# A change to a kernel

A Trainium2 kernel in Tile for eight cores. Each change is traced through the code before it is run; then its result is given, and at the end why.

## The inputs

From the reference program:

~~~python
D_MODEL = 1024
BATCH = 1
SEQ = 512
DEPTH = 1
N_META = 16
D_FF = 2816
RET_HEADS = 4
RET_DK = 256
RET_DV = 512
RET_CHUNK = 128
ATT_HEADS = 8
ATT_DH = 128
IDX_HEADS = 8
IDX_DH = 64
TOPK_MAX = 256
DSA_QBLOCK = 32
ROPE_THETA = 10000.0
EPS = 1e-6
RET_QK = RET_HEADS * RET_DK
RET_V = RET_HEADS * RET_DV
ATT_W = ATT_HEADS * ATT_DH
IDX_Q = IDX_HEADS * IDX_DH
IN_SPLITS = (RET_QK, RET_QK, RET_V, RET_V, ATT_W, ATT_W, ATT_W, IDX_Q, IDX_DH, IDX_HEADS, D_MODEL, D_MODEL)
D_IN = sum(IN_SPLITS)
kernel_name = 'hybrid_retention_dsa_macaron'
_drawn_inputs = setup_float32
def setup_float32(seed: int = 0) -> dict:
    key = jax.random.key(0)
    ks = jax.random.split(key, 16)
    f32 = jnp.float32
    def dense(k, fan_in, fan_out):
        return jax.random.normal(k, (DEPTH, fan_in, fan_out), f32) * fan_in ** -0.5
    def gain(k, shape):
        return 1.0 + 0.02 * jax.random.normal(k, shape, f32)
    return {
        'x': jax.random.normal(ks[0], (BATCH, SEQ, D_MODEL), f32),
        'meta_tokens': jax.random.normal(ks[1], (N_META, D_MODEL), f32),
        'ffn1_norm': gain(ks[2], (DEPTH, D_MODEL)),
        'ffn1_w_gate': dense(ks[3], D_MODEL, D_FF),
        'ffn1_w_up': dense(ks[4], D_MODEL, D_FF),
        'ffn1_w_down': dense(ks[5], D_FF, D_MODEL),
        'mix_norm': gain(ks[6], (DEPTH, D_MODEL)),
        'w_in': dense(ks[7], D_MODEL, D_IN),
        'w_ret_out': dense(ks[8], RET_V, D_MODEL),
        'w_att_out': dense(ks[9], ATT_W, D_MODEL),
        'w_mix_out': dense(ks[10], D_MODEL, D_MODEL),
        'ffn2_norm': gain(ks[11], (DEPTH, D_MODEL)),
        'ffn2_w_gate': dense(ks[12], D_MODEL, D_FF),
        'ffn2_w_up': dense(ks[13], D_MODEL, D_FF),
        'ffn2_w_down': dense(ks[14], D_FF, D_MODEL),
        'final_norm': gain(ks[15], (D_MODEL,)),
    }
def setup_float32(seed=0):
    import zlib
    import numpy as np
    out = dict(_drawn_inputs(seed))
    spreads = {}
    factors = {'ffn1_norm': 5.001, 'mix_norm': 3.563, 'ffn2_norm': 7.467, 'final_norm': 2.86}
    for name, (base, spread) in spreads.items():
        noise = np.random.default_rng([zlib.crc32(name.encode()), seed]).standard_normal(out[name].shape)
        drawn = base * np.exp(spread * noise) if base else spread * noise
        out[name] = __import__('jax').numpy.asarray(drawn.astype(out[name].dtype))
    for name, factor in factors.items():
        out[name] = (out[name] * factor).astype(out[name].dtype)
    return out
def setup_inputs():
    return {k: jnp.asarray(v).astype(jnp.bfloat16) for k, v in setup_float32(0).items()}
~~~

## The kernel

This version passes the check below. Parts that the changes do not touch are left out, as marked.

~~~python
import ml_dtypes
import numpy as np
import concourse.bass as bass
from concourse import mybir
from concourse.kernels.custom_comms import mesh
from concourse.kernels.custom_comms.operand import DstId, remote_transfer
from concourse.libnrt import PhysicalAddress, get_dma_mask_from_physical, logical_to_physical_core_id
BF = mybir.dt.bfloat16
HF = mybir.dt.float16
F32 = mybir.dt.float32
ALU = mybir.AluOpType
ACTF = mybir.ActivationFunctionType
AX = mybir.AxisListType
N_META = 16
SEQ = 512
T = SEQ + N_META
EPS = 1e-6
NEG = -1e30
HALVES = ((0, 256), (256, 272))
NT = (32, 34)
O_RQ, O_RK, O_RV, O_RG = 0, 1024, 2048, 4096
O_AQ, O_AK, O_AV = 6144, 7168, 8192
O_IQ, O_IK, O_IW, O_GR, O_GA = 9216, 9728, 9792, 9800, 10824
def input_shard_spec():
    c = ("core_a", "core_b", "hbm")
    return {
        "ffn1_w_gate": (None, None, c),
        "ffn1_w_up": (None, None, c),
        "ffn1_w_down": (None, c, None),
        "ffn2_w_gate": (None, None, c),
        "ffn2_w_up": (None, None, c),
        "ffn2_w_down": (None, c, None),
        "w_ret_out": (None, c, None),
    }
def _tables():
# ... lines 36 to 39 left out
    def rope(d, reps, pp):
        f = (10000.0 ** (-np.arange(0, d, 2, dtype=np.float64) / d)).astype(np.float32)
        ang = (f[:, None] * pp.astype(np.float32)[None, :]).astype(np.float64)
        return np.stack([np.tile(np.cos(ang), (reps, 1)), np.tile(np.sin(ang), (reps, 1))], 1)
# ... lines 44 to 79 left out
def kernel(tc, ins, outs):
    nc = tc.nc
    groups = [list(range(8))]
    tabs = {k: nc.inline_tensor(np.ascontiguousarray(v), name="tab_" + k) for k, v in _tables().items()}
    pid = nc.sync.partition_id()
    pidv = nc.vector.partition_id()
    pidt = nc.tensor.partition_id()
    def xchg(out, in_, stream, rearrange=None, repeat=None, sizes=None):
        mesh.tile_mesh_einops_device(
            tc, out, in_, rearrange=rearrange, repeat=repeat, sizes=sizes, replica_groups=groups, stream=stream
        )
    def swap_pair(out, in_):
# ... lines 92 to 111 left out
    ):
        def acc(shape, dt=F32, name="acc"):
            return PS.tile(shape, dt, name=name, tag="acc")
        def aux(shape, dt=F32, name="aux"):
            return PX.tile(shape, dt, name=name, tag="aux")
        def tf(shape, name):
            return TM.tile(shape, F32, name=name, tag="f", bufs=4)
        def th(shape, name, dt=HF):
            return TM.tile(shape, dt, name=name, tag="h", bufs=8)
        gate = [None]
        def raw(i):
            return getattr(i, "ins", i)
        def after(inst):
            gate[0] = raw(inst)
        def load(out, in_, eng=None):
            d = (eng or nc.sync).dma_start(out=out, in_=in_)
            if gate[0] is not None:
                tc.add_manual_dep(
                    raw(d),
                    gate[0].name,
                    mybir.DependencyInfo(mybir.DependencyClass.Sync, mybir.DependencyReason.DATA),
                    reason="pace the loads",
                )
                gate[0] = None
            return d
        mm = nc.tensor.matmul
        TT = nc.vector.tensor_tensor
        act_fn = nc.scalar.activation
        def table(name):
            nc.scalar.preload_act_table_set(name)
        LNEXP, SILU, ARS = "natural_log_exp_and_others", "silu_and_others", "abs_reciprocal_sqrt_and_small"
        bigA = S.tile([128, 2, 8, T], BF, name="bigA", tag="A")
        xT, xsq = bigA[:, 0], bigA[:, 1]
        bigB = S.tile([128, 2, 8 * T], HF, name="bigB", tag="B")
        part1 = bigB[:, 1]
        bigC = S.tile([128, 2, 8 * T], HF, name="bigC", tag="C")
        rcv1, u1 = bigC[:, 0], bigC[:, 1]
        bigD = S.tile([128, 2, 8 * T], HF, name="bigD", tag="D")
        u2 = bigD[:, 0]
        wiq = bigD[:, 1, 0:4096].bitcast(BF).rearrange("p (k f) -> p k f", k=8)
        act1 = S.tile([128, 3 * T], HF, name="act1", tag="act")
        def region(ap, hf, k=8):
            lo, n = HALVES[hf]
            return ap[:, k * lo : k * (lo + n)]
        def half(ap, hf, k=8):
            return region(ap, hf, k).rearrange("p (k t) -> p k t", k=k)
        def blocks(ap, hf):
            return region(ap, hf).rearrange("p (R k t) -> p R k t", R=8, k=8)
        with tc.manual_schedule(engines={mybir.EngineType.PE, mybir.EngineType.Activation, mybir.EngineType.SP}):
            nrm = S.tile([32, 128], BF, name="nrm")
            nc.sync.dma_start(out=nrm[0:8, :], in_=ins["ffn1_norm"][0].rearrange("(k p) -> k p", p=128))
            trib = S.tile([128, 2, 128], BF, name="trib")
            nc.scalar.dma_start(out=trib[:], in_=tabs["trib"][:])
            wg1 = W.tile([128, 8, 352], BF, name="wg1", tag="wg")
            wu1 = W.tile([128, 8, 352], BF, name="wu1", tag="wu")
            wd1 = W.tile([128, 3, 1024], BF, name="wd1", tag="wd")
            wgr = ins["ffn1_w_gate"][0].rearrange("(k p) f -> p k f", p=128)
            wur = ins["ffn1_w_up"][0].rearrange("(k p) f -> p k f", p=128)
            def load_gu(kk, eng):
                load(wg1[:, 2 * kk : 2 * kk + 2, :], wgr[:, 2 * kk : 2 * kk + 2, :], eng)
                load(wu1[:, 2 * kk : 2 * kk + 2, :], wur[:, 2 * kk : 2 * kk + 2, :], eng)
            for kk in range(4):
                nc.sync.dma_start_transpose(
                    out=xT[:, 2 * kk : 2 * kk + 2, 0:SEQ], in_=ins["x"][0][:, 256 * kk : 256 * kk + 256]
                )
            nc.sync.dma_start_transpose(out=xT[:, :, SEQ:T], in_=ins["meta_tokens"][:, :])
            for kk in range(4):
                load_gu(kk, nc.sync if kk > 1 else nc.scalar)
            def load_down(wd, src):
                load(wd[:, 0:2, :], src[0:256, :].rearrange("(j p) d -> p j d", p=128))
                load(wd[32:128, 2, :], src[256:352, :])
            eyes = S.tile([128, 2, 128], HF, name="eyes")
            load(eyes[:], tabs["eyes"][:])
            for i, nm in enumerate(("mix_norm", "ffn2_norm", "final_norm")):
                v = ins[nm] if nm == "final_norm" else ins[nm][0]
                load(nrm[8 * i + 8 : 8 * i + 16, :], v.rearrange("(k p) -> k p", p=128))
            eye16, i4 = eyes[:, 0, :], eyes[:, 1, :]
            tri, eyeb = trib[:, 0, :], trib[:, 1, :]
            nc.gpsimd.memset(wd1[0:32, 2, :], 0.0)
            load_down(wd1, ins["ffn1_w_down"][0])
            win = ins["w_in"][0].rearrange("(k p) f -> p k f", p=128)
            def load_win(name, off, n, mul=None, div=1, tag=None):
                t = W.tile([128, 8, n], BF, name=name, tag=tag or name)
                idx = off if mul is None else (pid // div if div > 1 else pid) * mul + off
                load(t[:], win[:, :, bass.ds(idx, n)] if mul is not None else win[:, :, off : off + n])
                return t
            wik = W.tile([128, 8, 2, 64], BF, name="wik")
            load(wik[:, :, 0, :], win[:, :, O_IK : O_IK + 64])
            load(wik[:, :, 1, :], win[:, :, O_IK : O_IK + 64])
            rot = S.tile([128, 2, 128], HF, name="rot")
            load(rot[:], tabs["rot"][:])
            ctab = {
                "att": S.tile([128, 2, T], HF, name="c_att", tag="c_att"),
                "ret": S.tile([128, 2, T], BF, name="c_ret", tag="c_ret"),
            }
            cown = S.tile([128, 2, 64], HF, name="cown")
            load(cown[:], tabs["idx_own"][bass.ds(pid, 1)].rearrange("o p c t -> (o p) c t"))
            wak = load_win("wak", O_AK, 128, 128)
            load(ctab["att"][:], tabs["att"][:])
            wiw = load_win("wiw", O_IW, 8)
            load(wiq, win[:, :, O_IQ : O_IQ + 512])
            onesb = S.tile([128, 128], BF, name="onesb")
            nc.gpsimd.memset(onesb[:], 1.0)
            epst = S.tile([128, 1], F32, name="epst")
            nc.vector.memset(epst[:], EPS)
            gT = S.tile([128, 32], F32, name="gT")
            def gains(i):
                return gT[:, 8 * i : 8 * i + 8]
            def gain_b(i, n):
                return gains(i).unsqueeze(2).to_broadcast([128, 8, n])
            zb = S.tile([128, 512], BF, name="zb")
            nc.vector.memset(zb[:], 0.0)
            def warm(n):
                wps = aux([128, 512], name="warm")
                for _ in range(n):
                    mm(wps[:], lhsT=onesb[:], rhs=zb[:], start=True, stop=True, skip_group_check=True)
            pg = aux([128, 8], BF)
            nc.tensor.transpose(pg[:], nrm[0:8, :], eyeb[0:8, 0:8])
            warm(6)
            nc.vector.tensor_copy(out=gT[:, 0:8], in_=pg[:])
            def rsqrt_act(out, in_, scale):
                act_fn(out=out, in_=in_, func=ACTF.Abs_reciprocal_sqrt, scale=scale, bias=epst[0 : out.shape[0], :])
            table(ARS)
            u1b = half(u1, 1)
            for k in range(8):
                g = gT[:, k : k + 1]
                nc.vector.tensor_scalar(out=half(u1, 0)[:, k, :], in0=xT[:, k, 0:256], scalar1=g, scalar2=None, op0=ALU.mult)
                nc.vector.tensor_scalar(
                    out=u1b[:, k, :].rearrange("p (S t) -> p S t", S=8)[:, :, 0:32],
                    in0=xT[:, k, 256:512].rearrange("p (S t) -> p S t", S=8), scalar1=g, scalar2=None, op0=ALU.mult,
                )
                if k < 7:
                    act_fn(out=xsq[:, k, 0:SEQ], in_=xT[:, k, 0:SEQ], func=ACTF.Square)
                else:
                    TT(out=xsq[:, k, 0:SEQ], in0=xT[:, k, 0:SEQ], in1=xT[:, k, 0:SEQ], op=ALU.mult)
            act_fn(out=xsq[:, :, SEQ:T], in_=xT[:, :, SEQ:T], func=ACTF.Square)
            for j in range(2):
                TT(
                    out=u1b[:].rearrange("p k (S t) -> p k S t", S=8)[:, :, :, 32 + j],
                    in0=xT[:, :, SEQ:T].rearrange("p k (S t) -> p k S t", S=8)[:, :, :, j], in1=gain_b(0, 8), op=ALU.mult,
                )
            r1 = S.tile([128, T], HF, name="r1")
            r1b = r1[:, 256:T].rearrange("p (S t) -> p S t", S=8)
            ss1 = [aux([128, 272], name=f"ss1{hf}") for hf in range(2)]
            def ss_mm(k):
                for hf, (lo, n) in enumerate(HALVES):
                    mm(ss1[hf][:, 0:n], lhsT=onesb[:], rhs=xsq[:, k, lo : lo + n], start=k == 0, stop=k == 7)
            xown = S.tile([128, 8 * 66], BF, name="xown")
            xo = [xown[:, 0:256].rearrange("p (k t) -> p k t", k=8), xown[:, 256:528].rearrange("p (k t) -> p k t", k=8)]
            nc.vector.tensor_copy(out=xo[0], in_=xT[:, :, bass.ds(pidv * 32, 32)])
            nc.vector.tensor_copy(out=xo[1][:, :, 0:32], in_=xT[:, :, bass.ds(pidv * 32 + 256, 32)])
            nc.vector.tensor_copy(out=xo[1][:, :, 32:34], in_=xT[:, :, bass.ds(pidv * 2 + SEQ, 2)])
            fcols = ((0, 128), (128, 128), (224, 128))
            def gate_up(j, u, wg, wu, n, post, first=acc):
                f0, fn = fcols[j]
                pp = []
                for w in (wg, wu):
                    a = first([128, 272], name="gu")
                    first = acc
                    for k in range(8):
                        last = mm(a[:, 0:n], lhsT=w[:, k, f0 : f0 + fn], rhs=u(k), start=k == 0, stop=k == 7)
                    pp.append(a)
                post(pp[0][:, 0:n], pp[1][:, 0:n])
                return last
            def swiglu(g, u, dst, dt):
                s = th([128, 272], "gs", dt)
                n = g.shape[1]
                act_fn(out=s[:, 0:n], in_=g, func=ACTF.Silu)
                TT(out=dst, in0=s[:, 0:n], in1=u, op=ALU.mult)
            def swiglu1(g, u, dst, r):
                t, s = th([128, 272], "gr"), th([128, 272], "gs")
                n = g.shape[1]
                TT(out=t[:, 0:n], in0=g, in1=r, op=ALU.mult)
                act_fn(out=s[:, 0:n], in_=t[:, 0:n], func=ACTF.Silu)
                TT(out=s[:, 0:n], in0=s[:, 0:n], in1=r, op=ALU.mult)
                TT(out=dst, in0=s[:, 0:n], in1=u, op=ALU.mult)
            def down(ds, wd, act, dst, n, scale):
                for d in ds:
                    a = acc([128, 272], name="dn")
                    for j in range(3):
                        mm(a[:, 0:n], lhsT=wd[:, j, d * 128 : d * 128 + 128], rhs=act[:, j, :], start=j == 0, stop=j == 2)
                    src = a[:, 0:n].rearrange("p (S t) -> p S t", S=8)
                    if d % 2 == 0:
                        last = nc.scalar.mul(out=dst[:, :, d, :], in_=src, mul=scale)
                    else:
                        last = nc.vector.tensor_scalar(out=dst[:, :, d, :], in0=src, scalar1=scale, scalar2=None, op0=ALU.mult)
                return last
            def gu1(j, first=acc):
                dst = half(act1[:], 1, 3)[:, j, :]
                return gate_up(
                    j, lambda k: u1b[:, k, :], wg1, wu1, 272, lambda g, u: swiglu1(g, u, dst, r1[:, 256:T]), first
                )
            def down1(hf, ds):
                return down(ds, wd1, half(act1[:], hf, 3), blocks(part1, hf), HALVES[hf][1], 0.5)
            def e1(hf):
                xchg(
                    region(rcv1, hf).rearrange("p (R f) -> p R f", R=8), region(part1, hf).rearrange("p (S f) -> p S f", S=8),
                    f"e1{hf}", rearrange="R p S f -> S p R f",
                )
            h1own = S.tile([128, 8, 64], F32, name="h1own")
            uown = S.tile([128, 8, 2, 64], HF, name="uown", tag="uown")
            u2o = S.tile([128, 8 * 66], HF, name="u2o")
            def reduce1(hf):
                n = 8 * NT[hf]
                hp = acc([128, 8, NT[hf]], name="hp")
                flat = hp[:].rearrange("p k t -> p (k t)")
                mm(flat, lhsT=eyeb, rhs=xo[hf].rearrange("p k t -> p (k t)"), start=True, stop=False)
                rv = region(rcv1, hf).rearrange("p (R f) -> p R f", R=8)
                for r in range(8):
                    last = mm(flat, lhsT=eye16, rhs=rv[:, r, :], start=False, stop=r == 7)
                hsq = th([128, 8, NT[hf]], "hsq", BF)
                act_fn(out=hsq[:], in_=hp[:], func=ACTF.Square)
                hg = tf([128, 8, NT[hf]], "hg")
                TT(out=hg[:], in0=hp[:], in1=gain_b(1, NT[hf]), op=ALU.mult)
                return hp, hsq, hg, last
            def finish1(hf, st):
                hp, hsq, hg, _ = st
                nt = NT[hf]
                ps = aux([128, 34], name="ss2")
                for k in range(8):
                    mm(ps[:, 0:nt], lhsT=onesb[:], rhs=hsq[:, k, :], start=k == 0, stop=k == 7)
                r2 = TM.tile([128, 1, 34], F32, name="r2", tag="r2", bufs=2)
                rsqrt_act(r2[:, 0, 0:nt], ps[:, 0:nt], 1.0 / 1024)
                uo = u2o[:, 0:256] if hf == 0 else u2o[:, 256:528]
                o = uo.rearrange("p (k t) -> p k t", k=8)
                TT(out=o, in0=hg[:], in1=r2[:, :, 0:nt].to_broadcast([128, 8, nt]), op=ALU.mult)
                xchg(region(u2, hf).rearrange("p (R f) -> p R f", R=8), uo, f"e2{hf}", repeat="R p f -> S p R f")
                for b in range(2):
                    nc.vector.tensor_copy(out=uown[:, :, b, hf * 32 : hf * 32 + 32], in_=o[:, :, 0:32])
                nc.scalar.copy(out=h1own[:, :, hf * 32 : hf * 32 + 32], in_=hp[:, :, 0:32])
            gua = [[acc([128, 256], name="gua") for _ in range(2)] for _ in range(3)]
            for k in range(8):
                for j, (f0, fn) in enumerate(fcols):
                    for w, a in zip((wg1, wu1), gua[j]):
                        mm(a[:], lhsT=w[:, k, f0 : f0 + fn], rhs=half(u1, 0)[:, k, :], start=k == 0, stop=k == 7)
                if k in (5, 7):
                    for kk in range(k - 5, k - 1) if k == 5 else range(4, 8):
                        ss_mm(kk)
            rsqrt_act(r1[:, 0:256], ss1[0][:, 0:256], 1.0 / 1024)
            rsqrt_act(r1b[:, :, 0:32], ss1[1][:, 0:256].rearrange("p (S t) -> p S t", S=8), 1.0 / 1024)
            rsqrt_act(r1b[:, :, 32:34], ss1[1][:, 256:272].rearrange("p (S t) -> p S t", S=8), 1.0 / 1024)
            table(SILU)
            for j in range(3):
                swiglu1(gua[j][0][:], gua[j][1][:], half(act1[:], 0, 3)[:, j, :], r1[:, 0:256])
            pg2 = aux([128, 32], BF)
            nc.tensor.transpose(pg2[:], nrm[:], eyeb[0:32, 0:32])
            nc.vector.tensor_copy(out=gT[:, 8:32], in_=pg2[:, 8:32])
            wao = S.tile([128, 8, 1024], BF, name="wao", tag="A")
            def load4(w, nm, qs):
                for q in qs:
                    sl = slice(2 * q, 2 * q + 2)
                    load(w[:, sl, :], ins[nm][0].rearrange("(k p) d -> p k d", p=128)[:, sl, :])
            after(gu1(0, aux))
            load4(wao, "w_att_out", range(2))
            down1(0, range(8))
            e1(0)
            m1 = gu1(1)
            after(m1)
            wv = W.tile([128, 8, 384], BF, name="wv")
            load(wv[:, :, 0:256], win[:, :, bass.ds(pid * 256 + O_RV, 256)])
            load(wv[:, :, 256:384], win[:, :, bass.ds(pid * 128 + O_AV, 128)])
            waq = load_win("waq", O_AQ, 128, 128)
            gu1(2)
            table(ARS)
            st0 = reduce1(0)
            down1(1, range(2))
            finish1(0, st0)
            down1(1, range(2, 8))
            e1(1)
            def u2c(hf, k, meta=False):
                v = blocks(u2, hf)[:, :, k, :]
                return v if meta or hf == 0 else v[:, :, 0:32]
            pend = []
            def flush():
                q = pend[:]
                pend.clear()
                for f in q:
                    f()
            def proj(w, hf, meta=False, name="pj"):
                a = acc([128, 272], name=name)
                n = 272 if meta and hf else 256
                for k in range(8):
                    last = mm(a[:, 0:n], lhsT=w(k), rhs=u2c(hf, k, meta), start=k == 0, stop=k == 7)
                proj.last = last
                flush()
                return a[:, 0:n]
            def tabv(ap, hf, meta):
                if hf == 0:
                    return ap[:, 0:256].rearrange("p (R t) -> p R t", R=8)
                v = ap[:, 256:528].rearrange("p (R t) -> p R t", R=8)
                return v if meta else v[:, :, 0:32]
            def b3(ap):
                return ap.rearrange("p (R t) -> p R t", R=8)
            def evac16(a):
                n = a.shape[1]
                x = th([128, 272], "x16")
                nc.scalar.copy(out=x[:, 0:n], in_=a)
                return x[:, 0:n]
            def rope_rot(out, x16, cos, sin, ridx, mout=None):
                n = x16.shape[1]
                def go():
                    p = aux([128, 272], name="rotp")
                    mm(p[:, 0:n], lhsT=rot[:, ridx, :], rhs=x16, start=True, stop=True)
                    t1, t2 = th([128, 272], "rt1"), th([128, 272], "rt2")
                    TT(out=b3(t1[:, 0:n]), in0=b3(x16), in1=cos, op=ALU.mult)
                    TT(out=b3(t2[:, 0:n]), in0=b3(p[:, 0:n]), in1=sin, op=ALU.mult)
                    if mout is None:
                        TT(out=out, in0=t1[:, 0:n], in1=t2[:, 0:n], op=ALU.add)
                    else:
                        for o, sl in ((out, slice(0, 32)), (mout, slice(32, 34))):
                            TT(out=b3(o), in0=b3(t1[:, 0:n])[:, :, sl], in1=b3(t2[:, 0:n])[:, :, sl], op=ALU.add)
                pend.append(go)
            ikown = S.tile([128, 64], HF, name="ikown")
            ikall = S.tile([128, 8, 64], HF, name="ikall", tag="ikT")
            kv = S.tile([128, 512 + 656], HF, name="kv", tag="kv")
            nc.gpsimd.memset(kv[:, 1040:1168], 0.0)
            aqT = S.tile([128, SEQ], HF, name="aqT")
            vR = S.tile([128, 4, 256], BF, name="vR")
            vRm = S.tile([16, 256], BF, name="vRm")
            def do_ak(hf):
                a = proj(lambda k: wak[:, k, :], hf, meta=True)
                ct = ctab["att"]
                o = 512 * hf
                rope_rot(
                    kv[:, o : o + 256], evac16(a), tabv(ct[:, 0, :], hf, True), tabv(ct[:, 1, :], hf, True), 0,
                    mout=kv[:, 768:784] if hf else None,
                )
            def natural(hf):
# ... lines 440 to 454 left out
            def do_v(hf, mid=None):
                un = uns[hf] if hf in uns else natural(hf)
                for t in range(2):
                    a = acc([128, 384], name="pv")
# ... lines 459 to 461 left out
                    if mid is not None:
                        mid()
                        mid = None
                    o = (256 if hf == 0 else 784) + 128 * t
                    nc.scalar.copy(out=kv[:, o : o + 128], in_=a[:, 256:384])
                    nc.scalar.copy(out=vR[:, 2 * hf + t, :], in_=a[:, 0:256])
# ... lines 468 to 473 left out
            def do_aq(hf):
                a = proj(lambda k: waq[:, k, :], hf)
                ct = ctab["att"]
                lo = HALVES[hf][0]
                rope_rot(aqT[:, lo : lo + 256], evac16(a), tabv(ct[:, 0, :], hf, False), tabv(ct[:, 1, :], hf, False), 0)
            qkb = S.tile([128, 2, 2, T], BF, name="qkb", tag="c_idx")
            qk = qkb[:, 0]
            def do_rqk(w, dst, hf, meta):
                lo = HALVES[hf][0]
                xx = []
                for m in range(2):
                    a = proj(lambda k: w[:, k, m * 128 : m * 128 + 128], hf, meta=meta)
                    n = a.shape[1]
                    x = th([128, 272], f"xr{m}", BF)
                    nc.scalar.copy(out=x[:, 0:n], in_=a)
                    xx.append(b3(x[:, 0:n]))
                c = tabv(ctab["ret"][:, 0, :], hf, meta)
                s = tabv(ctab["ret"][:, 1, :], hf, meta)
                t = [b3(th([128, 272], f"xt{i}", BF)[:, 0:n]) for i in range(4)]
                nc.vector.tensor_tensor(out=t[1], in0=xx[1], in1=s, op=ALU.mult)
                nc.vector.tensor_tensor(out=t[3], in0=xx[0], in1=s, op=ALU.mult)
# ... lines 495 to 502 left out
            rgT = S.tile([128, 2, SEQ], BF, name="rgT", tag="rgT")
            gt = S.tile([128, 2, SEQ], BF, name="gt")
            def do_rg(hf):
                lo = HALVES[hf][0]
                for m in range(2):
                    a = proj(lambda k: wrg[:, k, m * 128 : m * 128 + 128], hf)
                    act_fn(out=rgT[:, m, lo : lo + 256], in_=a, func=ACTF.Silu)
            def do_gates(hf):
                lo = HALVES[hf][0]
                for m in range(2):
                    a = proj(lambda k: wgt[:, k, m, :], hf)
                    act_fn(out=gt[:, m, lo : lo + 256], in_=a, func=ACTF.Tanh, scale=0.5)
            kvall = S.tile([128, 8 * 1168], HF, name="kvall", tag="C")
            kvh = [kvall[:, 0:4096].rearrange("p (R f) -> p R f", R=8), kvall[:, 4096:9344].rearrange("p (R f) -> p R f", R=8)]
            qown = S.tile([128, 8, 2, 32], HF, name="qown")
            gown = S.tile([128, 8, 4, 32], BF, name="gown")
            iqT = S.tile([128, 4, 2, 64], HF, name="iqT")
            nc.gpsimd.memset(iqT[:], 0.0)
            dgw = S.tile([128, 4, 128], HF, name="dgw", tag="dgw")
            iqs = {}
            def iq_a():
# ... lines 524 to 527 left out
                for k in range(8):
                    mm(pq[:, 4, :], lhsT=wik[:, k, :, :], rhs=uown[:, k, 0, :], start=k == 0, stop=k == 7)
                iqr = th([128, 5, 64], "iqr")
                nc.scalar.copy(out=iqr[:], in_=pq[:])
                pw = aux([128, 8], name="pw")
                for k in range(8):
                    mm(pw[:], lhsT=uown[:, k, :, :].rearrange("p b t -> p (b t)"), rhs=wiw[:, k, :], start=k == 0, stop=k == 7)
                wsel = S.tile([128, 4], F32, name="wsel")
# ... lines 536 to 542 left out
                def go():
# ... lines 544 to 547 left out
                    )
                    it1, it2 = th([128, 5, 64], "it1"), th([128, 5, 64], "it2")
                    TT(out=it1[:], in0=iqr[:], in1=cown[:, 0:1, :].to_broadcast([128, 5, 64]), op=ALU.mult)
                    TT(out=it2[:], in0=pq2[:], in1=cown[:, 1:2, :].to_broadcast([128, 5, 64]), op=ALU.mult)
# ... lines 552 to 558 left out
            def score_pair(m, sms_):
                sm = acc([128, SEQ], name="sm")
                mm(sm[:], lhsT=iqT[:, m, :, :].rearrange("p b t -> p (b t)"), rhs=ikall[:].rearrange("p R (h t) -> p h R t", h=2), start=True, stop=True)
                rl = th([128, SEQ], "rl")
                act_fn(out=rl[:], in_=sm[:], func=ACTF.Relu)
                sms_.append(rl)
            def combine(m, rl):
                if m == 0:
                    sc[0] = acc([128, SEQ], name="sc")
                mm(sc[0][:], lhsT=dgw[:, m, :], rhs=rl[:], start=m == 0, stop=m == 3)
            msk = S.tile([128, SEQ], F32, name="msk")
            def topk():
                sfull = S.tile([128, SEQ], F32, name="sfull", tag="sfull")
                TT(out=sfull[:], in0=sc[0][:], in1=mask[:], op=ALU.add)
                wk = [S.tile([128, 256], F32, name=f"wk{i}") for i in range(2)]
                nc.vector.tensor_copy(out=wk[0][0:64, :], in_=sfull[0:64, 0:256])
                nc.vector.tensor_copy(out=wk[0][64:128, :], in_=sfull[64:128, 256:512])
                tops = S.tile([128, 16, 8], F32, name="tops")
# ... lines 577 to 581 left out
                tb = S.tile([64, 128], F32, name="tb")
                nc.vector.tensor_copy(out=tb[:], in_=tops[64:128, :, :].rearrange("p a b -> p (a b)"))
                thr = S.tile([128, 1], F32, name="thr")
                tmx = S.tile([64, 128], F32, name="tmx")
# ... lines 586 to 593 left out
            mask = S.tile([128, SEQ], F32, name="mask", tag="mask")
            load(mask[:], tabs["mask"][bass.ds(pid, 1)].rearrange("o p k -> (o p) k"))
            wqk = W.tile([128, 8, 256], BF, name="wqk", tag="wg")
# ... lines 597 to 608 left out
            wgt = W.tile([128, 8, 2, 128], BF, name="wgt")
            load(wgt[:, :, 0, :], win[:, :, bass.ds(pid * 128 + O_GR, 128)])
            load(wgt[:, :, 1, :], win[:, :, bass.ds(pid * 128 + O_GA, 128)])
            kdec = S.tile([128, 5], F32, name="kdec")
            load(kdec[:], tabs["kdec"][bass.ds(pid // 2, 1)].rearrange("o p c -> (o p) c"))
            tdec = S.tile([64, 8], F32, name="tdec")
            load(tdec[:], tabs["tdec"][bass.ds(pid, 1)].rearrange("o p c -> (o p) c"))
            wro = W.tile([128, 2, 1024], BF, name="wro", tag="wd")
            load(wro[:], ins["w_ret_out"][0].rearrange("(j p) d -> p j d", p=128))
            load4(wao, "w_att_out", range(2, 4))
            wmx = S.tile([128, 8, 1024], BF, name="wmx", tag="B")
            wg2 = W.tile([128, 8, 352], BF, name="wg2", tag="wg")
            wu2 = W.tile([128, 8, 352], BF, name="wu2", tag="wu")
            for w, nm in ((wg2, "ffn2_w_gate"), (wu2, "ffn2_w_up")):
                for q in range(2):
                    sl = slice(4 * q, 4 * q + 4)
                    load(w[:, sl, :], ins[nm][0].rearrange("(k p) f -> p k f", p=128)[:, sl, :])
            uns[1] = natural(1)
            rls = []
# ... lines 628 to 633 left out
            xchg(
                qown[:], aqT[:].rearrange("p (h f) -> p h f", h=2), "qx", rearrange="R p h (S t) -> S p R h t",
                sizes=dict(S=8, t=32),
            )
            combine(0, rls[0])
# ... lines 639 to 649 left out
            sTm = S.tile([16, SEQ], BF, name="sTm")
            yg = S.tile([128, 2, 4, 8, 16], BF, name="yg", tag="yg")
            ysq = S.tile([128, 2, 4, 8, 16], BF, name="ysq", tag="ysq")
            part5 = S.tile([128, 4, 1024], BF, name="part5", tag="P")
            rcv5 = S.tile([64, 8, 1024], BF, name="rcv5", tag="D")
            slot = (pidt % 2, 1 - pidt % 2)
            def kq(o, m, lo, hi):
                return qkb[:, bass.ds(slot[o], 1), m, lo:hi].rearrange("p o t -> p (o t)")
            def ret_scores():
                for jt in range(4):
# ... lines 660 to 663 left out
                    st = S.tile([128, SEQ - q0], BF, name=f"sT{jt}")
# ... lines 665 to 671 left out
            def ret_y(m):
                y = acc([128, SEQ], name="yret")
                for jt in range(4):
                    mm(y[:, jt * 128 : SEQ], lhsT=vR[:, jt, m * 128 : m * 128 + 128], rhs=sT[jt][:], start=jt == 0, stop=False)
                mm(y[:], lhsT=vRm[:, m * 128 : m * 128 + 128], rhs=sTm[:], start=False, stop=True)
                perm = lambda ap, h: ap[:, 256 * h : 256 * h + 256].rearrange("p (S j a) -> p S j a", S=8, j=2)
                operm = lambda ap, h: ap[:, m, 2 * h : 2 * h + 2].rearrange("p j S a -> p S j a")
                yc = th([128, SEQ], "yc", BF)
                nc.scalar.copy(out=yc[:], in_=y[:])
                for h in range(2):
                    act_fn(out=operm(ysq, h), in_=perm(y[:], h), func=ACTF.Square)
                    TT(out=operm(yg, h), in0=perm(yc[:], h), in1=perm(rgT[:, m, :], h), op=ALU.mult)
            s5 = S.tile([128, 4, 1], F32, name="s5")
            r5 = S.tile([64, 8, 1], F32, name="r5")
            def ret_sums():
                ps5 = aux([128, 4], name="ps5")
                for i in range(4):
                    for m in range(2):
                        mm(
                            ps5[:, i : i + 1], lhsT=ysq[:, m, i].rearrange("p S a -> p (S a)"), rhs=onesb[:, 0:1],
                            start=m == 0, stop=m == 1, skip_group_check=True,
                        )
                nc.vector.tensor_copy(out=s5[:, :, 0], in_=ps5[:])
                xchg(r5[:], s5[:], "s5", rearrange="R (S a) i d -> S (i a) R d", sizes=dict(S=8, a=16))
            def ret_out(i, dve):
                for h in range(2):
                    a = acc([128, 512], name="ro")
                    for m in range(2):
                        mm(
                            a[:], lhsT=yg[:, m, i].rearrange("p S a -> p (S a)"), rhs=wro[:, m, h * 512 : h * 512 + 512],
                            start=m == 0, stop=m == 1,
                        )
                    if dve[h]:
                        nc.vector.tensor_copy(out=part5[:, i, h * 512 : h * 512 + 512], in_=a[:])
                    else:
                        nc.scalar.copy(out=part5[:, i, h * 512 : h * 512 + 512], in_=a[:])
            def ret_send():
                xchg(rcv5[:], part5[:], "r5", rearrange="R (S a) i d -> S (i a) R d", sizes=dict(S=8, a=16))
            def q_of(h):
                return qown[:, h, :, :].rearrange("p h t -> p (h t)")
            sc_att = 128.0 ** -0.5
            mx = S.tile([128, 4], F32, name="mx")
            nmx = S.tile([128, 4], F32, name="nmx")
            rsum = S.tile([128, 4], F32, name="rsum")
            rinv = S.tile([128, 4], F32, name="rinv")
# ... lines 717 to 734 left out
            def att_exp(m):
                pe = th([128, T], "pe")
                act_fn(
                    out=pe[:], in_=sms[m][:], func=ACTF.Exp, scale=sc_att, bias=nmx[:, m : m + 1],
                    accum_out=rsum[:, m : m + 1],
                )
                nc.vector.reciprocal(out=rinv[:, m : m + 1], in_=rsum[:, m : m + 1])
                dg = TM.tile([128, 128], HF, name="dg", tag="dg", bufs=4)
                nc.vector.tensor_scalar(out=dg[:], in0=eye16, scalar1=rinv[:, m : m + 1], scalar2=None, op0=ALU.mult)
                pes.append(pe)
                dgs.append(dg)
            def att_pt(m):
# ... lines 747 to 751 left out
                mm(ptm[:], lhsT=pe[:, SEQ:T], rhs=dg[:], start=True, stop=True)
                pts = th([128, 4, 128], "pts")
                if m % 2:
                    nc.scalar.copy(out=pts[:], in_=pt[:])
                else:
                    nc.vector.tensor_copy(out=pts[:], in_=pt[:])
                ptms = TM.tile([16, 128], HF, name="ptms", tag="ptms", bufs=4)
                nc.scalar.copy(out=ptms[:], in_=ptm[:])
                ptss.append((pts, ptms))
            def att_pv(m):
# ... lines 762 to 765 left out
                for b in range(2):
                    h = 2 * m + b
                    for kt in range(4):
                        o = (256 if kt < 2 else 272) + 128 * (kt % 2)
                        mm(
                            py[:, h, :], lhsT=kvh[kt // 2][:, h, o : o + 128], rhs=pts[:, kt, b * 64 : b * 64 + 64],
# ... lines 772 to 777 left out
            sst = S.tile([64, 4], F32, name="sst")
            rst = S.tile([64, 4, 1], F32, name="rst")
            dr = S.tile([64, 4, 64], BF, name="dr")
            pyx = {}
            ya = S.tile([128, 8, 64], BF, name="ya", tag="dgw")
            mg1 = S.tile([128, 8, 64], F32, name="mg1", tag="c_ret")
            mg2 = S.tile([128, 8, 64], F32, name="mg2", tag="sfull")
            mg = S.tile([128, 8, 64], BF, name="mg", tag="ikT")
            def ret_norm():
                r5v = r5[:].rearrange("p (h b) o -> p h (b o)", b=2)
                TT(out=sst[:], in0=r5v[:, :, 0], in1=r5v[:, :, 1], op=ALU.add)
                TT(out=sst[:], in0=sst[:], in1=tdec[:, 4:8], op=ALU.mult)
                t = S.tile([64, 4], F32, name="lnt")
                act_fn(out=t[:], in_=sst[:], func=ACTF.Ln, bias=epst[0:64, :])
                act_fn(out=rst[:, :, 0], in_=t[:], func=ACTF.Exp, scale=-0.5)
                TT(out=rst[:, :, 0], in0=rst[:, :, 0], in1=tdec[:, 0:4], op=ALU.mult)
                TT(
                    out=dr[:], in0=eyeb[0:64, 0:64].unsqueeze(1).to_broadcast([64, 4, 64]),
                    in1=rst[:].to_broadcast([64, 4, 64]), op=ALU.mult,
                )
            def ret_sum():
                pyx["r"] = [acc([128, 4, 64], name="pyr") for _ in range(2)]
                for d in range(8):
                    for r in range(8):
                        mm(
                            pyx["r"][d // 4][:, d % 4, :], lhsT=rcv5[:, r, d * 128 : d * 128 + 128], rhs=dr[:, r // 2, :],
                            start=r == 0, stop=r == 7, skip_group_check=True,
                        )
            def att_out(m):
                nc.vector.tensor_copy(out=ya[:, 2 * m : 2 * m + 2, :], in_=pyy[0][:, 2 * m : 2 * m + 2, :])
                def go():
                    if m == 0:
                        pyx["a"] = acc([128, 8, 64], name="pya")
                    for k in (2 * m, 2 * m + 1):
                        for d in range(8):
                            mm(
                                pyx["a"][:, d, :], lhsT=wao[:, k, d * 128 : d * 128 + 128], rhs=ya[:, k, :],
                                start=k == 0 and d == 0, stop=k == 7, skip_group_check=True,
                            )
                return go
# ... lines 818 to 824 left out
            xchg(
                gown[:], gt[:].rearrange("p g (h f) -> p (g h) f", h=2), "gx", rearrange="R p q (S t) -> S p R q t",
                sizes=dict(S=8, t=32),
            )
            pmeta = aux([128, 4, 16], name="pmeta")
# ... lines 830 to 834 left out
            sms = [S.tile([128, T], F32, name=f"sms{i}", tag=("c_idx", "c_att", "uown", "kT")[i]) for i in range(4)]
            for m in range(4):
                nc.scalar.copy(out=sms[m][:, SEQ:T], in_=pmeta[:, m, :])
            m0 = S.tile([128, 4], F32, name="m0")
# ... lines 839 to 853 left out
            wd2 = W.tile([128, 3, 1024], BF, name="wd2", tag="wd")
            nc.gpsimd.memset(wd2[0:32, 2, :], 0.0)
            load_down(wd2, ins["ffn2_w_down"][0])
            att_pt(0)
            att_exp(3)
# ... lines 859 to 869 left out
            o1()
            att_pv(3)
            o3 = att_out(3)
            o2()
            o3()
            table(ARS)
            ret_sum()
            pm = acc([128, 8, 64], name="pm")
            for q in range(4):
                ks = slice(2 * q, 2 * q + 2)
                nc.vector.scalar_tensor_tensor(
                    out=mg2[:, ks], in0=gown[:, ks, 2:4, :].rearrange("p k h t -> p k (h t)"), scalar=1.0,
                    in1=pyx["a"][:, ks], op0=ALU.add, op1=ALU.mult,
                )
            for q in range(4):
                ks = slice(2 * q, 2 * q + 2)
                nc.vector.scalar_tensor_tensor(
                    out=mg1[:, ks], in0=gown[:, ks, 0:2, :].rearrange("p k h t -> p k (h t)"), scalar=1.0,
                    in1=pyx["r"][q // 2][:, 2 * (q % 2) : 2 * (q % 2) + 2], op0=ALU.add, op1=ALU.mult,
                )
                TT(out=mg[:, ks], in0=mg1[:, ks], in1=mg2[:, ks], op=ALU.add)
                for k in range(2 * q, 2 * q + 2):
                    for d in range(8):
                        mm(
                            pm[:, d, :], lhsT=wmx[:, k, d * 128 : d * 128 + 128], rhs=mg[:, k, :],
                            start=k == 0 and d == 0, stop=k == 7, skip_group_check=True,
                        )
            PIECES = ((0, 16), (32, 32), (16, 16))
            h2 = S.tile([128, 8, 64], F32, name="h2", tag="rgT")
            sizes = [64 * n for _, n in PIECES]
            u3 = [S.tile([128, f], BF, name=f"u3_{i}", tag=t) for i, (f, t) in enumerate(zip(sizes, ("r1", "P", "qT")))]
            act2 = S.tile([128, 3 * 512], BF, name="act2", tag="act")
            part7 = [S.tile([128, f], BF, name=f"part7_{i}", tag=t) for i, (f, t) in enumerate(zip(sizes, ("yg", "C", "ysq")))]
            rcv7 = [S.tile([128, f], BF, name=f"rcv7_{i}", tag=t) for i, (f, t) in enumerate(zip(sizes, ("c_ret", "A", "sfull")))]
            base = [0, 16, 48]
            def piece(ap, i, per):
                b, n = base[i], PIECES[i][1]
                return ap[:, per * b : per * (b + n)]
            def send_u3(i):
                o, n = PIECES[i]
                sl = slice(o, o + n)
                nc.vector.scalar_tensor_tensor(
                    out=h2[:, :, sl], in0=pm[:, :, sl], scalar=0.5, in1=h1own[:, :, sl], op0=ALU.mult, op1=ALU.add
                )
                h2q = th([128, 8, n], "h2q", BF)
                act_fn(out=h2q[:], in_=h2[:, :, sl], func=ACTF.Square)
                h2g = tf([128, 8, n], "h2g")
                TT(out=h2g[:], in0=h2[:, :, sl], in1=gain_b(2, n), op=ALU.mult)
                warm(3)
                ps3 = aux([128, n], name="ps3")
                for k in range(8):
                    mm(ps3[:], lhsT=onesb[:], rhs=h2q[:, k, :], start=k == 0, stop=k == 7)
                r3 = TM.tile([128, 1, n], F32, name="r3", tag="r2", bufs=2)
                rsqrt_act(r3[:, 0, :], ps3[:], 1.0 / 1024)
                u3o = TM.tile([128, 8, n], BF, name="u3o", tag="u3o", bufs=3)
                TT(out=u3o[:], in0=h2g[:], in1=r3[:].to_broadcast([128, 8, n]), op=ALU.mult)
                xchg(
                    u3[i][:].rearrange("p (R f) -> p R f", R=8), u3o[:].rearrange("p k t -> p (k t)"), f"u3{i}",
                    repeat="R p f -> S p R f",
                )
            for i in range(3):
                send_u3(i)
            table(SILU)
            warm(2)
            def gu2(i, j):
                n = PIECES[i][1]
                v = u3[i][:].rearrange("p (R k t) -> p R k t", R=8, k=8)
                a = piece(act2[:], i, 24).rearrange("p (j t) -> p j t", j=3)
                return gate_up(j, lambda k: v[:, :, k, :], wg2, wu2, 8 * n, lambda g, u: swiglu(g, u, a[:, j, :], BF))
            def down2(i, ds):
                n = PIECES[i][1]
                a = piece(act2[:], i, 24).rearrange("p (j t) -> p j t", j=3)
                return down(ds, wd2, a, part7[i][:].rearrange("p (S k t) -> p S k t", S=8, k=8), 8 * n, 1.0)
            def e7(i):
                r = lambda ap: ap.rearrange("p (S f) -> p S f", S=8)
                xchg(r(rcv7[i][:]), r(part7[i][:]), f"e7{i}", rearrange="R p S f -> S p R f")
            def reduce2(i):
# ... lines 947 to 950 left out
                for r in range(8):
                    mm(z[:].rearrange("p k t -> p (k t)"), lhsT=eyeb, rhs=rv[:, r, :], start=r == 0, stop=r == 7)
                h3 = tf([128, 8, n], "h3")
                nc.vector.scalar_tensor_tensor(out=h3[:], in0=z[:], scalar=0.5, in1=h2[:, :, sl], op0=ALU.mult, op1=ALU.add)
                h3q = th([128, 8, n], "h3q", BF)
                act_fn(out=h3q[:], in_=h3[:], func=ACTF.Square)
                h3g = tf([128, 8, n], "h3g")
                TT(out=h3g[:], in0=h3[:], in1=gain_b(3, n), op=ALU.mult)
                return h3q, h3g
            def finish2(i, st):
# ... lines 961 to 963 left out
                for k in range(8):
                    mm(pz[:], lhsT=onesb[:], rhs=h3q[:, k, :], start=k == 0, stop=k == 7)
                rz = TM.tile([128, 1, n], F32, name="rz", tag="r2", bufs=2)
                rsqrt_act(rz[:, 0, :], pz[:], 1.0 / 1024)
                yb = th([128, 2, n, 4], "yb", BF)
                TT(
                    out=yb[:].rearrange("p h t j -> p j h t"), in0=h3g[:].rearrange("p (j h) t -> p j h t", h=2),
# ... lines 971 to 973 left out
            def send_y(i, yb):
# ... lines 975 to 981 left out
                yo = TM.tile([4 * n, 256], BF, name="yo", tag="yo", bufs=2)
                send_y.last = nc.vector.tensor_copy(out=yo[:], in_=yt[:])
                yall = S.tile([4 * n, 8, 256], BF, name=f"yall{i}")
                xchg(yall[:], yo[:], f"y8{i}", repeat="R p f -> S p R f")
                return yall
            def store(i, yall):
                o, n = PIECES[i]
                ov = outs[0][0].rearrange("(h R t) (j d) -> h R (t j) d", h=2, R=8, j=4)[o // 32]
                a = 4 * (o % 32)
                load(ov[:, a : a + 4 * n, :].rearrange("R q d -> q R d"), yall[:])
# ... lines 992 to 1012 left out
            a1 = send_y(1, y1)
            warm(2)
            s2 = reduce2(2)
            y2 = finish2(2, s2)
# ... lines 1017 to 1021 left out
~~~

## The check

Each version is built for the chip and then run in the instruction-level simulator with its race detector on. The run must end, and the outputs must be finite and agree with the reference within bounds. A version can fail by a data race, a semaphore race, a deadlock, NaN or inf, wrong values, a read of memory that it has not written, or a refusal by the build. The simulator fills memory that was never written with NaN and refuses most reads of bytes that still belong to an earlier tile. Tile gives a tile its slot at its first write; tiles of one tag take their slots in the order in which the code first writes them, while other ready work may be reordered; a deadlock over slots is found when the kernel is built.

## Change 1, to the kernel above

~~~diff
--- before.py
+++ after.py
@@ -159,7 +159,7 @@
             return region(ap, hf).rearrange("p (R k t) -> p R k t", R=8, k=8)
         with tc.manual_schedule(engines={mybir.EngineType.PE, mybir.EngineType.Activation, mybir.EngineType.SP}):
             nrm = S.tile([32, 128], BF, name="nrm")
-            nc.sync.dma_start(out=nrm[0:8, :], in_=ins["ffn1_norm"][0].rearrange("(k p) -> k p", p=128))
+            nc.scalar.dma_start(out=nrm[0:8, :], in_=ins["ffn1_norm"][0].rearrange("(k p) -> k p", p=128))
             trib = S.tile([128, 2, 128], BF, name="trib")
             nc.scalar.dma_start(out=trib[:], in_=tabs["trib"][:])
             wg1 = W.tile([128, 8, 352], BF, name="wg1", tag="wg")
@@ -176,7 +176,7 @@
                 )
             nc.sync.dma_start_transpose(out=xT[:, :, SEQ:T], in_=ins["meta_tokens"][:, :])
             for kk in range(4):
-                load_gu(kk, nc.sync if kk > 1 else nc.scalar)
+                load_gu(kk, nc.sync if kk else nc.scalar)
             def load_down(wd, src):
                 load(wd[:, 0:2, :], src[0:256, :].rearrange("(j p) d -> p j d", p=128))
                 load(wd[32:128, 2, :], src[256:352, :])
@@ -211,7 +211,7 @@
             wiw = load_win("wiw", O_IW, 8)
             load(wiq, win[:, :, O_IQ : O_IQ + 512])
             onesb = S.tile([128, 128], BF, name="onesb")
-            nc.gpsimd.memset(onesb[:], 1.0)
+            nc.vector.memset(onesb[:], 1.0)
             epst = S.tile([128, 1], F32, name="epst")
             nc.vector.memset(epst[:], EPS)
             gT = S.tile([128, 32], F32, name="gT")
@@ -226,8 +226,9 @@
                 for _ in range(n):
                     mm(wps[:], lhsT=onesb[:], rhs=zb[:], start=True, stop=True, skip_group_check=True)
             pg = aux([128, 8], BF)
+            warm(4)
             nc.tensor.transpose(pg[:], nrm[0:8, :], eyeb[0:8, 0:8])
-            warm(6)
+            warm(3)
             nc.vector.tensor_copy(out=gT[:, 0:8], in_=pg[:])
             def rsqrt_act(out, in_, scale):
                 act_fn(out=out, in_=in_, func=ACTF.Abs_reciprocal_sqrt, scale=scale, bias=epst[0 : out.shape[0], :])
@@ -250,7 +251,7 @@
                     out=u1b[:].rearrange("p k (S t) -> p k S t", S=8)[:, :, :, 32 + j],
                     in0=xT[:, :, SEQ:T].rearrange("p k (S t) -> p k S t", S=8)[:, :, :, j], in1=gain_b(0, 8), op=ALU.mult,
                 )
-            r1 = S.tile([128, T], HF, name="r1")
+            r1 = S.tile([128, T], F32, name="r1")
             r1b = r1[:, 256:T].rearrange("p (S t) -> p S t", S=8)
             ss1 = [aux([128, 272], name=f"ss1{hf}") for hf in range(2)]
             def ss_mm(k):
@@ -279,7 +280,7 @@
                 act_fn(out=s[:, 0:n], in_=g, func=ACTF.Silu)
                 TT(out=dst, in0=s[:, 0:n], in1=u, op=ALU.mult)
             def swiglu1(g, u, dst, r):
-                t, s = th([128, 272], "gr"), th([128, 272], "gs")
+                t, s = tf([128, 272], "gr"), tf([128, 272], "gs")
                 n = g.shape[1]
                 TT(out=t[:, 0:n], in0=g, in1=r, op=ALU.mult)
                 act_fn(out=s[:, 0:n], in_=t[:, 0:n], func=ACTF.Silu)
@@ -344,8 +345,13 @@
                 for j, (f0, fn) in enumerate(fcols):
                     for w, a in zip((wg1, wu1), gua[j]):
                         mm(a[:], lhsT=w[:, k, f0 : f0 + fn], rhs=half(u1, 0)[:, k, :], start=k == 0, stop=k == 7)
-                if k in (5, 7):
-                    for kk in range(k - 5, k - 1) if k == 5 else range(4, 8):
+                if k == 1:
+                    warm(2)
+                    for kk in range(4):
+                        ss_mm(kk)
+                    warm(2)
+                if k == 3:
+                    for kk in range(4, 8):
                         ss_mm(kk)
             rsqrt_act(r1[:, 0:256], ss1[0][:, 0:256], 1.0 / 1024)
             rsqrt_act(r1b[:, :, 0:32], ss1[1][:, 0:256].rearrange("p (S t) -> p S t", S=8), 1.0 / 1024)
@@ -897,7 +903,7 @@
             PIECES = ((0, 16), (32, 32), (16, 16))
             h2 = S.tile([128, 8, 64], F32, name="h2", tag="rgT")
             sizes = [64 * n for _, n in PIECES]
-            u3 = [S.tile([128, f], BF, name=f"u3_{i}", tag=t) for i, (f, t) in enumerate(zip(sizes, ("r1", "P", "qT")))]
+            u3 = [S.tile([128, f], BF, name=f"u3_{i}", tag=t) for i, (f, t) in enumerate(zip(sizes, ("u3_0", "P", "qT")))]
             act2 = S.tile([128, 3 * 512], BF, name="act2", tag="act")
             part7 = [S.tile([128, f], BF, name=f"part7_{i}", tag=t) for i, (f, t) in enumerate(zip(sizes, ("yg", "C", "ysq")))]
             rcv7 = [S.tile([128, f], BF, name=f"rcv7_{i}", tag=t) for i, (f, t) in enumerate(zip(sizes, ("c_ret", "A", "sfull")))]
~~~

### Trace

1. The hunks, in the diff's order.
 - The `nrm[0:8, :]` load moves from the SP queue to the Activation queue.
 - `load_gu(1)` moves from Activation to SP (`wg1`/`wu1` columns 2:4 of k).
 - The `onesb` memset moves from GpSimd to Vector.
 - `warm(4)` is added before the `pg` transpose, and `warm(6)` after it becomes `warm(3)`. Each call makes one PSUM tile of tag "aux".
 - `r1` goes from HF to F32 (1056 to 2112 bytes per partition).
 - `swiglu1` temporaries go from `th` (tag "h", 8 slots) to `tf` (tag "f", 4 slots, F32).
 - In the `gua` loop, the `ss_mm` calls move from k = 5 and 7 to k = 1 and 3, with `warm(2)` before and after the first four. Tag "aux" again.
 - `u3_0` leaves tag "r1" for a tag of its own, 2048 bytes.

2. The queue moves. `nrm[0:8, :]` is read by `nc.tensor.transpose(pg[:], nrm[0:8, :], eyeb[0:8, 0:8])`, which depends on that load whichever queue issued it. The Trainium skill says that DMAs from SP and ACT run on the same 16 engines and that only the completion semaphore orders them; Tile generates that wait. `load` takes the engine as an argument, and `gate[0]` is still None at `load_gu`, so no pacing edge moves. These are plain copies without a cast, legal on both queues. Closed.

3. `onesb` on Vector. It is a BF SBUF tile of [128, 128], written in full before its first reader, the new `warm(4)`. `zb`, the other operand of `warm`, is memset just above `def warm`. Both writers stand ahead of the first `mm`, so no unwritten byte is read.

4. `r1` in F32. Writers are the three `rsqrt_act` calls: columns 0:256, then per S group of 34, columns 0:32 and 32:34 of 256:528, all 528. Readers are `swiglu1(..., r1[:, 0:256])` and `r1[:, 256:T]`. Slices count elements, so nothing shifts. `TT(out=t, in0=g, in1=r)` has one PSUM input and one SBUF input; `TT(out=dst, in0=s, in1=u)` likewise. The one-PSUM-input rule of Vector holds, and the dtypes are ordinary.

5. Tag "f" with 4 slots. A [128, 272] F32 tile is 1088 bytes, and `hg` at [128, 8, 34] is 1088 bytes too, so the slot size stays. First writes in order for the first half: gr0, gs0, gr1, gs1, gr2, gs2. Does the fifth tile block? gr2 can take the slot of gr0, released by the Silu of j = 0; gs2 can take the slot of gs0, released by the last TT of j = 0. Both stand earlier and depend on nothing later. `hg` of `reduce1(0)` lives until `finish1(0)`, with only `down1(1, range(2))` between, which takes no "f" tile. No cycle there.

6. Space. `r1`/`u3_0` shared 2048 bytes before; now 2112 + 2048, growth 2112 bytes. Several tiles and the pool opening are in lines left out, so no total can be formed.

7. The aux slots. How many are there? The pool lines are left out, but a bound follows from printed code. `gua` makes 3 x 2 = 6 tiles of tag "acc". The loop over k is outermost, and each `a` is written at k = 0 and accumulated until k = 7, so all six are live at once. A PSUM tile is padded to one bank, and the Trainium skill gives 8 banks of 2 KiB per partition. PS therefore takes at least 6 banks, which leaves PX at most 2. The parent also needs at least 2: `ss1[0]` and `ss1[1]` are both aux and accumulate interleaved in `ss_mm`. So aux has exactly 2 slots.

8. The first aux tiles. By first write: wpsA (`warm(4)`), pg, wpsB (`warm(3)`). wpsA takes slot 0, pg slot 1. wpsB needs slot 0, free when the four matmuls of wpsA finish; they come earlier on PE. pg is released by `nc.vector.tensor_copy(out=gT[:, 0:8], in_=pg[:])`, which waits only for the transpose. Fine so far. The `gua` matmuls of k = 0 and 1 use no aux tile.

9. The k = 1 trip. `warm(2)` makes wpsC: pg's slot 1 is free after the copy into `gT`, and the matmuls on PE pass. Then `for kk in range(4): ss_mm(kk)`. At kk = 0, `ss1[0]` first writes and takes slot 0 (wpsB done), and `ss1[1]` takes slot 1 (wpsC done). Both slots are now held. `stop=k == 7` is far off.

10. The next line at k = 1 is the second `warm(2)`. It calls `wps = aux([128, 512], name="warm")`, a third tile, wpsD, whose first `mm` needs an aux slot. Which holder can release one? `ss1[0]` still has accessors `ss_mm(4..7)` at k = 3 and `rsqrt_act(r1[:, 0:256], ss1[0][:, 0:256], ...)` after the loop. `ss1[1]` still has the same matmuls and the two `rsqrt_act(r1b...)` calls. A release depends on all accessors, so neither slot comes free before the loop has ended.

11. Could PE go past wpsD? The block is `tc.manual_schedule(engines={mybir.EngineType.PE, mybir.EngineType.Activation, mybir.EngineType.SP})`, so PE keeps the written order. After wpsD stand the k = 2 and k = 3 `gua` matmuls and `ss_mm(4..7)`. The matmul of wpsD waits for the release of `ss1`, that release waits for `rsqrt_act`, and `rsqrt_act` waits for `ss_mm(7)`, which is behind wpsD on PE. That is a closed cycle. In the parent no aux tile was asked for between the first `ss_mm` and the `rsqrt_act` calls: `warm(6)` came before both and `pg2` comes after.

12. Remaining places. At k = 3 only `ss_mm` runs, with no new tile. `u3_0` under its own tag is written by the exchange in `send_u3(0)` and read by `gu2`, under the same list entry; removing it from tag "r1" only drops a wait on readers of `r1`. No further fault is seen.

13. Weighing. The aux cycle is fixed by the bank count and does not depend on timing. A shortage of SBUF from 2112 more bytes is only possible and cannot be summed. The one assumption in the cycle is that PE keeps its written order, which the `manual_schedule` line names. The forecast is that the build reports a deadlock over the aux slots at the second `warm(2)` of k = 1.

Verdict before the run: it deadlocks (chance of passing: 6 in 100).

### Result

The version deadlocked.

~~~text
concourse.bass_interp.DeadlockException: Deadlock detected!
Tile kvall_544 (needed by I-657, InstRemoteDMABroadcastHostgenTriggerAnt from custom_comms/mesh.py::135) is waiting for a slot of tag 'C' of pool 's' (bufs=1); all of that tag's slots are held by bigC_117.
Tile warm_251 (needed by I-252, InstMatmult from kernel.py::227) is waiting for a slot of tag 'aux' of pool 'psx' (bufs=2); all of that tag's slots are held by ss10_213, ss11_214.
If the tiles on a line above must be live at the same time, raise bufs= for their tag or give some of them another tag.
Core 0, ins I-253, InstMatmult from kernel.py::227 deadlocked waiting for instruction I-252, InstMatmult from kernel.py::227 to start in instruction I-253
Core 0, ins I-254, InstMatmult from kernel.py::347 deadlocked waiting for instruction I-253, InstMatmult from kernel.py::227 to start in instruction I-254
Core 0, ins I-255, InstMatmult from kernel.py::347 deadlocked waiting for instruction I-254, InstMatmult from kernel.py::347 to start in instruction I-255
Core 0, ins I-256, InstMatmult from kernel.py::347 deadlocked waiting for instruction I-255, InstMatmult from kernel.py::347 to start in instruction I-256
Core 0, ins I-261, InstMatmult from kernel.py::347 deadlocked waiting for instruction I-260, InstMatmult from kernels/tile_own_9
~~~

## Trying a fix

Steps 9 to 11 found this fault: the waiting tile warm_251 (I-252, tag 'aux', bufs=2) is wpsD, and ss10_213 and ss11_214 are the two held sums. The repair must write every warm tile of k = 1 before ss_mm(0), so both warm-ups move ahead of it.

~~~diff
--- before.py
+++ after.py
@@ -347,8 +347,7 @@
                         mm(a[:], lhsT=w[:, k, f0 : f0 + fn], rhs=half(u1, 0)[:, k, :], start=k == 0, stop=k == 7)
                 if k == 1:
-                    warm(2)
+                    warm(4)
                     for kk in range(4):
                         ss_mm(kk)
-                    warm(2)
                 if k == 3:
                     for kk in range(4, 8):
~~~

Four filler matmuls stay at k = 1 in one aux tile, released on PE before the sums start. From ss_mm(0) to the rsqrt_act calls no aux tile is requested, so two slots suffice; the wait of kvall on bigC should vanish with the stall. The remaining risk is SBUF: r1 and u3_0 add 2112 bytes per partition, and the total rests on left-out lines. The F32 temporaries keep the size of an "f" slot. A pass is likely. Chance of passing: 88 in 100.

The patched version passed the check.

The pass confirms that the stall is cured and that the SBUF growth fits; the version was not run on a chip. No ordering wait is added. "must write every warm tile of k = 1 before ss_mm(0)" is too strong: by the same rule the second call could also stand behind the last `rsqrt_act` on `ss1`, though that was not run. "both warm-ups move ahead of it" is false: one already stood there. The patch gives up the filler between `ss_mm(3)` and the k = 2 matmuls. The wait of `kvall` on `bigC` went away with the stall, as the try expected, so it was a consequence and not a second fault. The change's other hunks were not tested alone.

## Why change 1 failed

The rule that decides the case has two halves: a tile takes its slot at its first write, which the check's text states, and the slot comes free only after all the tile's accessors, which is how Tile releases a tile. Before the change, no aux tile was first written between the first `ss_mm` and the last `rsqrt_act` on `ss1`, so the two sums could hold both slots. After it, the second `warm(2)` of k = 1 asks for a third aux tile in that span, and `ss_mm(4)` to `ss_mm(7)`, which both sums still need before their last readers can run, stand behind it on PE.

On a chip. The build stops while the instructions are being ordered, so no program exists and nothing reaches a chip.

The trace in hindsight. The forecast was right. Steps 9 to 11 decided it. One detail of step 10 is wrong: the `rsqrt_act` calls stand after the loop in the text, but they need only `ss_mm(7)`, which is at k = 3, so the slots could come free while PE still runs k = 4 to 7. The cycle does not depend on that, since `ss_mm(7)` is behind wpsD either way. The slot count in step 7 was derived without the pool line, from six live `gua` accumulators and 8 banks; the message confirms it. Step 11 leaned on `manual_schedule` keeping PE's order; the chain of waiting matmuls supports it. Step 6 left the total with the SBUF growth from `r1` in F32 and `u3_0`'s own tag unsummed; the patched version keeps both and passes, so that growth fits.

To carry over. When a first write of a new tile is inserted between the first write and the last access of other tiles of its tag, count the live tiles against the slots, and check whether the queue's fixed order puts the release behind the new tile.
